# A change to a kernel

A Trainium2 kernel in raw Bass. Each change is traced through the code before it is run; then its result is given, and at the end why.

## The inputs

From the reference program:

~~~python
D_MODEL = 1024
BATCH = 1
SEQ = 512
DEPTH = 1
DEC_BATCH = 8
DEC_SEQ = 4
PAST_LEN = 4096
PAGE_SIZE = 128
W_MIX = 512
N_BRANCH = 4
RG_BLOCKS = 8
RG_BLOCK = W_MIX // RG_BLOCKS
RG_CONV = 4
RG_C = 8.0
CONF_CONV = 31
POOL_WINDOWS = (2, 4, 8, 16)
POOL_GROUPS = len(POOL_WINDOWS)
POOL_GW = W_MIX // POOL_GROUPS
POOL_BUF = max(POOL_WINDOWS) - 1
SC_CONV = 3
D_FF = -(-8 * D_MODEL // (3 * 256)) * 256
IN_COLS = 8 * W_MIX + N_BRANCH * D_MODEL
ALPHA = (2 * DEPTH) ** 0.25
BETA = (8 * DEPTH) ** -0.25
LN_EPS = 1e-5
kernel_name = "hybrid_rglru_conformer_pool_shortconv_decode_step"
~~~

The reference program's inputs, by name, type and shape:

~~~text
x_prompt: float32 [1, 512, 1024]
x_sample: float32 [8, 4, 1024]
state_rglru_h: float32 [1, 8, 512]
state_rglru_conv: float32 [1, 8, 3, 512]
state_conformer_conv: float32 [1, 8, 30, 512]
state_pool: float32 [1, 8, 15, 512]
state_shortconv: float32 [1, 8, 2, 512]
w_in: float32 [1, 1024, 8192]
rg_conv_w: float32 [1, 4, 512]
rg_conv_b: float32 [1, 512]
rg_w_a: float32 [1, 8, 64, 64]
rg_b_a: float32 [1, 512]
rg_w_x: float32 [1, 8, 64, 64]
rg_b_x: float32 [1, 512]
rg_lambda: float32 [1, 512]
cf_conv_w: float32 [1, 31, 512]
cf_conv_b: float32 [1, 512]
cf_ln_g: float32 [1, 512]
cf_ln_b: float32 [1, 512]
pool_w: float32 [1, 4, 128, 128]
pool_scale: float32 [1, 512]
sc_conv_w: float32 [1, 3, 512]
w_branch: float32 [1, 4, 512, 1024]
w_out: float32 [1, 1024, 1024]
ln1_g: float32 [1, 1024]
ln1_b: float32 [1, 1024]
w_ff_gate: float32 [1, 1024, 2816]
w_ff_up: float32 [1, 1024, 2816]
w_ff_down: float32 [1, 2816, 1024]
ln2_g: float32 [1, 1024]
ln2_b: float32 [1, 1024]
~~~

## The kernel

This version passes the check below. Parts that the changes do not touch are left out, as marked.

~~~python
from contextlib import ExitStack
import concourse.bass as bass
from concourse import mybir
F32 = mybir.dt.float32
F32R = mybir.dt.float32r
ALU = mybir.AluOpType
ACT = mybir.ActivationFunctionType
ds = bass.ds
P = 128
D = 1024
W = 512
SEQ = 512
B, T = 8, 4
NT = SEQ + B * T
HALF = NT // 2
FF = 2816
KD, KW, KF = D // P, W // P, FF // P
# ... lines 18 to 23 left out
GATE_COL = 8 * W
# ... lines 25 to 46 left out
class Chain:
# ... lines 48 to 50 left out
    def link(self, ins):
        ins.then_inc(self.sem, 1)
# ... lines 53 to 56 left out
    def enter(self, i, per):
        self.start += self.local if isinstance(self.base, int) else 0
# ... lines 59 to 66 left out
def build(nc, i_, o_):
    with ExitStack() as ctx:
        def sem(name):
            return ctx.enter_context(nc.semaphore(name))
        CH = NT * 4
# ... lines 72 to 95 left out
        ident = new("ident", [P, P], F32)
# ... lines 97 to 105 left out
        bn_mv = new("bn_mv", [P, SEQ // P + 1, 2], F32)
        bn_rs = new("bn_rs", [P, SEQ // P + 1, 2], F32)
# ... lines 108 to 110 left out
        S = [at(f"scr{j}", [P, NT], F32, at_s + j * CH) for j in range(4)]
# ... lines 112 to 128 left out
        b_std = at("b_std", [P, NT], F32, at_v)
        b_mean = at("b_mean", [P, NT], F32, at_u + 4 * CH)
        b_tmp = at("b_tmp", [P, NT], F32, at_s + 2 * CH)
# ... lines 132 to 160 left out
        h_rows = at("h_rows", [1 + B, W], F32, at_u + 4 * CH)
# ... lines 162 to 200 left out
        def nth(q, d, per=1):
            return q * per + d if isinstance(q, int) else q[0] * (2 * per) + (q[1] * per + d)
        def has(q, back):
            return not isinstance(q, int) or q >= back
        def landed(q):
            half = q // 2 if isinstance(q, int) else q[0] + q[1] // 2
            return half * 16 + 16 * (LANDED_Q + 1)
        def hidden(q):
            return q + 2 if isinstance(q, int) else q[0] * 2 + (q[1] + 2)
# ... lines 210 to 212 left out
        misc_tok = at("misc_tok", [M_ROWS, W], F32, at_i + 4 * D)
        conf_tok = at("conf_tok", [120, 2, W], F32, at_i + 4 * D + 4 * W)
        pool_tok = at("pool_tok", [120, W], F32, at_i + 4 * D + 12 * W)
        ln_tok = at("ln_tok", [32, P], F32, at_i + 4 * D + 16 * W)
        sm_raw = at("sm_raw", [P, 12, P], F32, at_i + 4 * D + 16 * W + 4 * P)
        assert at_i + 4 * D + 16 * W + 4 * P + 48 * P <= at_y + 6 * KW * CH
# ... lines 219 to 237 left out
        aux = ctx.enter_context(nc.psum_tensor("aux", [P, 4, 512], F32))
# ... lines 239 to 278 left out
        unit_done = sem("unit_done")
# ... lines 280 to 284 left out
        dve = sem("dve_steps")
# ... lines 286 to 294 left out
        bsq_ready, bvar_ready, bstd_ready, bnorm_ready, bsig_ready = map(
            sem, ("bsq_ready", "bvar_ready", "bstd_ready", "bnorm_ready", "bsig_ready"))
# ... lines 297 to 330 left out
        bn_var, bn_std, bn_scale = sem("bn_var"), sem("bn_std"), sem("bn_scale")
# ... lines 332 to 350 left out
        def _(sp):
            nc.disable_value_cache = True
            def unit(u, s, src):
                if not (isinstance(u, int) and u < RING):
                    sp.wait_ge(w_lo_ready, u - (RING - 1))
                sp.dma_start(raw[s][:, 0:src.shape[1], :], src).then_inc(raw_landed[s], 16)
            def in_col(idx, c):
                return w_in[:, :, ds(IN_ORDER[idx] * W + c * P, P)]
# ... lines 359 to 506 left out
        def _(pool):
            pool.memset(ident[:, :], 0.0).then_inc(consts, 1)
            pool.wait_ge(consts, 1)
            pool.affine_select(out=ident[:, :], in_=ident[:, :], compare_op=ALU.not_equal, fill=1.0,
# ... lines 511 to 518 left out
            pool.memset(bn_mv[:, :, :], 1.0).then_inc(bn_zero, 1)
# ... lines 520 to 635 left out
        def _(act):
            def hi(u, s):
                count = (u // RING) * 16 + 16 if isinstance(u, int) else u_quot(u, s)
                if isinstance(u, int) and u >= U_DOWN:
# ... lines 640 to 705 left out
            act.activation(bn_rs[:, 0:1, 0:1], ones[:, 0:1], ACT.Copy).then_inc(tails_taken, 1)
# ... lines 707 to 710 left out
            def pack_tails(c):
                act.wait_ge(cin_used, c + 2)
                act.wait_ge(ax_used, c + 2)
                for (buf, w, n0, n1) in ((glu_pad, PAD_B, 0, 240), (cin_pad, PAD_C, 240, 360),
                                         (ax_pad, PAD_A, 360, 384), (dch_pad, PAD_D, 384, 400)):
                    ins = act.activation(steps(packed[:, n0:n1]), sa(buf, w, T, w), ACT.Copy)
                ins.then_inc(rows_packed, 1)
# ... lines 718 to 766 left out
            def g_high(j):
                act.wait_ge(g_made_ready, j + 1)
                act.activation(g_made_hi[j][:, :, :], g_made[j][:, :, :], ACT.Copy).then_inc(g_hi_ready, 1)
            def gt_high(g, j):
                act.wait_ge((gt1_ready, gt2_ready, gt4_ready)[j], g + 1)
                if not (isinstance(g, int) and g == 0):
# ... lines 773 to 782 left out
            def gate_quad(q, i, last=False):
                u, g = i * 4 + (U_MIX + 16 * q), quad_of(q, i)
                first = isinstance(g, int) and g == 0
# ... lines 786 to 797 left out
                    gt_high(g + 1, 1)
                used(u, 0)
                act.wait_ge(gc11_ready, g + 1)
                act.activation(sig[0][:, 0:HALF], sig[0][:, 0:HALF], ACT.Sigmoid)
                if not last:
                    act.wait_ge(gt3_ready, g + 2)
                used(u + 1, 1)
                act.wait_ge(gc22_ready, g + 1)
                act.activation(sig[1][:, :], sig[1][:, :], ACT.Sigmoid).then_inc(tile_out[0], 1)
                if q == 2:
                    branch_high(i)
                used(u + 2, 2)
                act.wait_ge(gp4_done, g + 1)
                act.activation(sig[0][:, HALF:NT], main[:, 0, 0:HALF], ACT.Sigmoid).then_inc(tile_out[0], 1)
                if not last:
                    gt_high(g + 1, 2)
                used(u + 3, 3)
            def keep_states(c):
                act.wait_ge(scan_done, c + 1)
                act.activation(h_last[:, c, 0:1], S[3][:, SEQ - 1:SEQ], ACT.Copy)
                act.activation(h_last[:, c, 1:1 + B],
                               steps(S[3][:, SEQ:NT])[:, :, T - 1:T].rearrange("p b o -> p (b o)"),
                               ACT.Copy).then_inc(h_kept, 1)
                act.wait_ge(rec_ready, c + 1)
                act.activation(Y_A[:, c, :], S[2][:, :], ACT.Copy).then_inc(ya_hi_ready, 1)
            def pairs(q, i, tails=False, jobs=False, to_quads=False):
                u = i * 4 + (U_MIX + 16 * q)
                if to_quads:
                    gate(u, 0, 0)
                    keep_states(i)
                    act.wait_ge(unit_done, u + 3)
                    act.activation(halves(sig[1][:, :]), slot(0), ACT.Sigmoid).then_inc(tile_out[0], 1)
                    for j in range(2):
                        gt_high(0, j)
                    act.wait_ge(gt3_ready, 1)
                    used(u + 1, 1)
                    hi(u + 2 + RING, 2)
                    used(u + 3, 3)
                    return
                if tails:
                    pack_tails(KW - 1)
                gate(u, 0, 0)
                if jobs:
                    side(4 * (i - 1))
                if q == 0 and i == 3:
                    g_high(3)
                used(u + 1, 1)
                if jobs:
                    side(4 * (i - 1) + 1)
                if tails:
                    store_tails(KW - 1)
                if q == 0 and i == 2:
                    act.wait_ge(bvar_ready, 1)
                    act.activation(b_std[:, :], b_std[:, :], ACT.Sqrt).then_inc(bstd_ready, 1)
                if q == 1 and isinstance(i, int):
                    for c in range(KW):
                        branch_gate(c)
                gate(u + 2, 2, 1)
                if q == 1 and isinstance(i, int):
                    act.wait_ge(sqrt_ready, 2)
# ... lines 858 to 870 stand in the diff
            pairs(0, 0, tails=True)
            act.wait_ge(tile_out[1], U_MIX // 2 + 2)
            act.activation(bsq[:, :, :], bconv[:, :, :], ACT.Square).then_inc(bsq_ready, 1)
            act.wait_ge(tails_stored, 1 + 9 * 16 * KW)
            act.activation(agate[:, :, :], agate[:, :, :], ACT.Gelu_apprx_tanh).then_inc(gelu_ready, 1)
            for i in range(1, KD // 2):
                pairs(0, i, jobs=True)
            act.wait_ge(th_ready, KW)
            for j in (2, 3):
                act.wait_ge(spilled[j], 2 * 16)
            for c0, c1 in ((0, 1), (1, KW)):
                act.activation(sq_th[:, c0:c1, :], th[:, c0:c1, :], ACT.Sqrt, bias=1e-30).then_inc(sqrt_ready, 1)
            pairs(1, 0)
            with act.Fori(1, KD // 2 - 1) as i:
                pairs(1, i)
            pairs(1, KD // 2 - 1, to_quads=True)
            for i in range(KD // 2):
                gate_quad(2, i)
            act.wait_ge(h_turned, 1)
            act.activation(h_rows[:, :], aux[0:1 + B, 0, :], ACT.Copy).then_inc(h_copied, 1)
            with act.Fori(0, 3) as i:
                gate_quad(3, i)
            gate_quad(3, 3, last=True)
            def square(h, m):
                act.wait_ge(r_ready, h * KD + m + 1)
                part = merged[:, m, h * HALF:(h + 1) * HALF]
                if m == 0:
                    if h == 1:
                        act.wait_ge(acc_ready, 1)
                        act.wait_ge(sq_summed, KD - 2)
                    act.activation(sum_r, part, ACT.Copy)
                    act.activation(sum_q, part, ACT.Square).then_inc(rsq_ready, 1)
                    return
                if m == 1 and h == 1:
                    act.wait_ge(stat_done, 1)
                elif h * (KD - 2) + m - 2 > 0:
                    act.wait_ge(sq_summed, h * (KD - 2) + m - 2)
                act.activation(rsq[m % 2][:, :], part, ACT.Square).then_inc(rsq_ready, 1)
            def std(h):
                act.wait_ge(var_ready, h + 1)
                act.activation(norm_row[h][1], norm_row[h][1], ACT.Sqrt).then_inc(std_ready, 1)
            def affine(h, chunks):
                def part(buf, k):
                    return buf[:, k, h * HALF:(h + 1) * HALF]
                def x1_hi(k):
                    act.wait_ge(affine_ready, h * KD + k + 1)
                    act.activation(part(x_hi, k), part(merged, k), ACT.Copy).then_inc(x1_hi_ready, 1)
                for k in chunks:
                    act.wait_ge(norm_ready, h * KD + k + 1)
                    act.activation(part(merged, k), part(merged, k), ACT.Identity, scale=lnT[:, k:k + 1],
                                   bias=lnT[:, 8 + k:9 + k]).then_inc(affine_ready, 1)
                    if k > chunks[0]:
                        x1_hi(k - 1)
                x1_hi(chunks[-1])
            for m in range(KD):
                if m < RING:
                    act.wait_ge(raw_landed[m], ((U_OUT + RING) // RING) * 16 + 16)
                    act.wait_ge(unit_done, U_OUT)
                    act.activation(wx_hi[m][:, :, :], raw[m][:, :, :], ACT.Copy).then_inc(w_hi_ready, 1)
                square(0, m)
# ... lines 931 to 1065 left out
            act.activation(bn_rs[:, 0:1, 0:1], bn_mv[:, 0:1, 1:2], ACT.Sqrt, bias=EPS)
# ... lines 1067 to 1071 left out
            for n, (j0, j1, c0, c1) in enumerate(LAST):
                act.wait_ge(rows_turned, KD + n)
                ins = act.activation(r_tok[:, j0:j0 + 2, D - P:D],
                                     aux[:, 1 - n, 0:2 * P].rearrange("p (j n) -> p j n", j=2), ACT.Copy)
                if n == 0:
                    ins = act.activation(rs_tok[:, D - P:D], aux[0:B * T, 1, 2 * P:3 * P], ACT.Copy)
                ins.then_inc(rows_out, 1)
                act.wait_ge(bn_var, n + 1)
                act.activation(bn_rs[:, j0:j1, 0:1], bn_mv[:, j0:j1, 1:2], ACT.Sqrt, bias=EPS).then_inc(bn_std, 1)
                act.wait_ge(bn_scale, n + 1)
                for j, c in (((3, 0), (2, D // 2)), ((1, D // 2),))[n]:
                    t = r_tok[:, j, c:D]
                    act.activation(t, t, ACT.Identity, scale=bn_rs[:, j, 0:1], bias=bn_rs[:, j, 1:2])\
                       .then_inc(row_normed, 1)
        @block.tensor
        def _(pe):
            def passes(ps, pairs, last):
                n = len(pairs)
                for k, (wh, wl, xh, xl) in enumerate(pairs):
                    for j, (w, x) in enumerate(((wl, xh), (wh, xl), (wh, xh))):
                        for h in range(2):
                            mm = pe.matmul(ps[:, h, :], w, x[:, h * HALF:(h + 1) * HALF],
                                           start=(k == 0 and j == 0), stop=(last and k == n - 1 and j == 2))
                return mm
            def unit(u, s, xs, ps_slot, first=True, last=True, n0=0, ready=None):
                pe.wait_ge(w_lo_ready, u + 1)
                n = len(xs)
                for k, (xh, xl) in enumerate(xs):
                    if ready:
                        pe.wait_ge(ready, n0 + k + 1)
                    for j, (w, x) in enumerate(((w_lo, xh), (w_hi, xl), (w_hi, xh))):
                        for h in range(2):
                            ps = slot(ps_slot) if isinstance(ps_slot, int) else ps_slot
                            mm = pe.matmul(ps[:, h, :], w[s][:, k, :],
                                           x[:, h * HALF:(h + 1) * HALF],
                                           start=(first and k == 0 and j == 0),
                                           stop=(last and k == n - 1 and j == 2))
                mm.then_inc(unit_done, 1)
            pe.wait_ge(ident_ready, 1)
            for _ in range(8):
                pe.transpose(aux[:, 1, 0:P], ident[:, :], ident[:, :])
            pe.wait_ge(x_landed[4], 16)
            for k in range(KD):
                mm = pe.transpose(aux[:, 3, k * 32:k * 32 + 32], xs_tok[:, k * P:k * P + P],
                                  ident[0:32, 0:32])
            mm.then_inc(turned, 1)
            for _ in range(6):
                pe.transpose(aux[:, 1, 0:P], ident[:, :], ident[:, :])
            def turn_x(j):
                pe.wait_ge(x_landed[j], 16)
                h, n = j // 2, j % 2 * P
                for k in range(KD):
                    if j == 2 and k == KD - 2:
                        pe.wait_ge(x_lo_ready, 1)
                    mm = pe.transpose(turned_rows(h, k // 2)[:, k % 2, n:n + P], x_tok[:, j, k * P:k * P + P],
                                      ident[:, :])
                    if n and k % 2:
                        mm.then_inc(turned, 1)
            def first_unit(h, chunks):
                bank, cols = ((main[:, 0, 0:SPLIT], slice(0, SPLIT)),
                              (main[:, 1, 0:NT - SPLIT], slice(SPLIT, NT)))[h]
                for k in chunks:
                    pe.wait_ge(x_lo_ready, 4 * h + k // 2 + 2)
                    pe.wait_ge(*((first_lo_ready, 1) if k < KD // 2 else (w_lo_ready, 1)))
                    for t, (w, x) in enumerate(((w_lo, x_hi), (w_hi, x_lo), (w_hi, x_hi))):
                        mm = pe.matmul(bank, w[0][:, k, :], x[:, k, cols], start=(k == 0 and t == 0),
                                       stop=(k == KD - 1 and t == 2))
                return mm
            x_in = [(x_hi[:, k, :], x_lo[:, k, :]) for k in range(KD)]
# ... lines 1141 to 1148 stand in the diff
            first_unit(0, range(KD // 2, KD))
            first_unit(1, range(KD)).then_inc(unit_done, 1)
            unit(1, 1, x_in, 1)
            pe.wait_ge(small_landed, 16 * N_SMALL)
            for c in range(KW):
                pe.transpose(aux[:, 0, c * M_ROWS:(c + 1) * M_ROWS], misc_tok[:, c * P:c * P + P],
                             ident[0:M_ROWS, 0:M_ROWS])
            pe.transpose(aux[:, 0, KW * M_ROWS:KW * M_ROWS + 32], ln_tok[:, :], ident[0:32, 0:32])\
              .then_inc(turned, 1)
            for g in range(2):
                for c in range(2):
                    for half in range(2):
                        mm = pe.transpose(aux[:, 1 + g, c * 240 + half * 120:c * 240 + half * 120 + 120],
                                          conf_tok[:, half, (2 * g + c) * P:(2 * g + c + 1) * P],
                                          ident[0:120, 0:120])
                mm.then_inc(turned, 1)
            for c in range(KW):
                mm = pe.transpose(aux[:, 3, c * 120:c * 120 + 120], pool_tok[:, c * P:c * P + P],
                                  ident[0:120, 0:120])
            mm.then_inc(turned, 1)
            def turn_tails(c):
                pe.wait_ge(ax_used, c + 2)
                pe.wait_ge(tails_out, c + 1)
                for j, (buf, w) in enumerate(((ax_pad, PAD_A), (glu_pad, PAD_B), (cin_pad, PAD_C),
                                              (dch_pad, PAD_D))):
                    pe.transpose(aux[0:30, 1, j * P:j * P + P], buf[:, w + SEQ - 30:w + SEQ], ident[:, :])
                pe.wait_ge(rows_packed, c + 1)
                for j in range(3):
                    pe.transpose(aux[0:120, 0, j * P:j * P + P], packed[:, 120 * j:120 * j + 120], ident[:, :])
                pe.transpose(aux[0:40, 0, 3 * P:4 * P], packed[:, 360:400], ident[:, :])\
                  .then_inc(tails_taken, 1)
            with pe.Fori(0, KW - 1) as c:
                for idx in range(2, 8):
                    in_tile(idx, c)
                for idx in range(2):
                    in_tile(idx, c + 1)
                turn_tails(c)
            for idx in range(2, 8):
                in_tile(idx, KW - 1)
            def side(j):
                if j == 0:
                    pe.wait_ge(sm_lo_ready, 1)
                    pe.wait_ge(conf_done, KW)
                if j < KW:
                    c, t, src = j, 2 * KW + j, Y_C
                    pe.wait_ge(yc_made, c + 1)
                else:
                    c = (j - KW) // 2
                    t, src = ((j - KW) % 2) * KW + c, Y_A
                    pe.wait_ge(ax_used, c + 2)
                if j >= 2:
                    pe.wait_ge(side_out, j - 1)
                if j == KW:
                    pe.wait_ge(b_read, 1)
                passes(aslot(j % 2), [(sm_hi[:, t, :], sm_lo[:, t, :], src[:, c, :], src[:, KW + c, :])],
                       True).then_inc(side_done, 1)
            def b_sums():
                pe.wait_ge(bsq_summed, 1)
                for s, src in ((0, bsq[:, 1, :]), (1, bsq[:, 0, :])):
                    pe.wait_ge(side_out, KW - 1 + s)
# ... lines 1209 to 1241 left out
            def gate_quad(q, i, xs, branch_ready):
                u, g = i * 4 + (U_MIX + 16 * q), quad_of(q, i)
                t2_ = i * 2 + ((U_MIX + 16 * q) // 2 + 1)
                first = isinstance(g, int) and g == 0
# ... lines 1246 to 1273 left out
            for q in range(4):
                yq = (Y_D, Y_C, Y_A, Y_C)[q]
                xs = [(yq[:, k, :], yq[:, KW + k, :]) for k in range(KW)]
                if q == 3:
                    pe.wait_ge(h_kept, KW)
                    for c in range(KW):
                        mm = pe.transpose(aux[0:1 + B, 0, c * P:c * P + P], h_last[:, c, :], ident[:, :])
# ... lines 1281 to 1416 left out
            def turn_rows(m):
# ... lines 1418 to 1421 left out
                for j in range(NTILE):
                    pe.transpose(aux[:, m % 2, j * P:j * P + P], r[:, j * P:j * P + P], ident[:, :])
                pe.transpose(aux[0:B * T, 2 + m % 2, 0:P], r[:, SEQ:NT], ident[:, :]).then_inc(rows_turned, 1)
# ... lines 1425 to 1443 left out
            def turn_last(n):
# ... lines 1445 to 1447 left out
                for j in range(2):
                    mm = pe.transpose(aux[:, 1 - n, j * P:j * P + P], S[1][:, c0 + j * P:c0 + j * P + P], ident[:, :])
                if n == 0:
                    mm = pe.transpose(aux[0:B * T, 1, 2 * P:3 * P], S[1][:, SEQ:NT], ident[:, :])
                mm.then_inc(rows_turned, 1)
            pe.wait_ge(tile_out[1], T_DOWN + (KD - 1) // 2 + 1)
            for n, (j0, j1, c0, c1) in enumerate(LAST):
# ... lines 1455 to 1473 left out
        def _(ve):
# ... lines 1475 to 1639 left out
            def decay_start(c):
                s_d = S[0]
                if isinstance(c, int):
# ... lines 1643 to 1664 left out
                ve.tensor_tensor(s_b[:, :], s_x[:, :], agate[:, c, :], ALU.mult).then_inc(rec_ready, 1)
            def branch_low(c):
                s_b = S[2]
                ve.wait_ge(h_kept, c + 1)
                ve.wait_ge(ya_hi_ready, c + 1)
                ve.tensor_tensor(Y_A[:, c + KW, :], s_b[:, :], Y_A[:, c, :].bitcast(F32), ALU.subtract)\
                    .then_inc(ya_ready, 1)
                ve.wait_ge(ya_ready, c + 1)
            def statistics(n, mean, var, prod2, sem_out):
                ve.wait_ge(b_summed, 1)
                link(ve.tensor_scalar(halves(mean[:, :]), aslot(0), 1.0 / n, None, ALU.mult))
                after(ch.base + ch.local)
                ve.tensor_scalar(halves(var[:, :]), aslot(1), 1.0 / n, None, ALU.mult).then_inc(b_read, 1)
                after(link(ve.tensor_tensor(prod2[:, :], mean[:, :], mean[:, :], ALU.mult)))
                ve.wait_ge(b_read, 1)
                after(link(ve.tensor_tensor(var[:, :], var[:, :], prod2[:, :], ALU.subtract)))
                ve.tensor_scalar(var[:, :], var[:, :], 0.0, EPS, ALU.max, ALU.add).then_inc(sem_out, 1)
            ve.wait_ge(tails_taken, KW + 1)
            ve.wait_ge(yc_made, KW)
            KH_ = KD // 2
            def x_part(k0, h):
                part = (slice(None), slice(k0, k0 + KH_), slice(h * HALF, (h + 1) * HALF))
                return x_hi[part].bitcast(F32), x_lo[part].bitcast(F32)
            def g_sum(j, n0=0, n1=3):
                if j and n0 == 0:
                    ve.wait_ge(spilled[(0, 0, 0, 2)[j]], 2 * 16)
                t = g_made[j][:, :, :]
                kh, kl = (b[max(j - 1, 0)][:, :, :].bitcast(F32) for b in (g_made_hi, g_made_lo))
                (a11h, a11l), (a12h, a12l) = x_part(0, 0), x_part(KH_, 0)
                (a21h, a21l), (a22h, a22l) = x_part(0, 1), x_part(KH_, 1)
                steps_ = (((a21h, a22h, ALU.add), (t, a21l, ALU.add), (t, a22l, ALU.add)),
                          ((kl, kh, ALU.add), (t, a11h, ALU.subtract), (t, a11l, ALU.subtract)),
                          ((kl, kh, ALU.add), (a12h, t, ALU.subtract), (t, a12l, ALU.add)),
                          ((a11h, a21h, ALU.subtract), (t, a11l, ALU.add), (t, a21l, ALU.subtract)))[j]
                for n in range(n0, n1):
                    x, y_, op = steps_[n]
                    ins = ve.tensor_tensor(t, x, y_, op)
                    if n < 2:
                        after(link(ins))
                    else:
                        ins.then_inc(g_made_ready, 1)
            def g_low(j):
                ve.wait_ge(g_hi_ready, j + 1)
                ve.tensor_tensor(g_made_lo[j][:, :, :], g_made[j][:, :, :], g_made_hi[j][:, :, :].bitcast(F32),
                                 ALU.subtract).then_inc(g_lo_ready, 1)
                ve.wait_ge(g_lo_ready, j + 1)
            def branch_norm(i):
                t = bconv[:, i, :]
                after(link(ve.tensor_tensor(t, t, b_mean[:, :], ALU.subtract)))
                ve.tensor_tensor(t, t, b_std[:, :], ALU.mult).then_inc(bnorm_ready, 1)
            product(0, 0, 0)
            g_sum(0)
            product(0, 0, 1)
            softplus()
            g_low(0)
            product(0, 1, 0)
            g_sum(1)
            product(0, 1, 1)
            g_low(1)
            for c in range(KW):
                ve.wait_ge(yc_ready, c + 1)
# ... lines 1726 to 1736 stand in the diff
            product(0, 2, 1)
            branch_norm(0)
            branch_norm(1)
            g_sum(3)
            product(0, 3, 0)
            g_low(3)
            branch_norm(2)
            branch_norm(3)
            product(0, 3, 1)
            decay_start(0)
            gb11, gb21 = raw[0][:, 0:KH_, :], raw[0][:, KH_:KD, :]
            gb12, gb22 = raw[1][:, 0:KH_, :], raw[1][:, KH_:KD, :]
            def gt_two(g, u):
                for s_ in range(2):
                    ve.wait_ge(raw_landed[s_], u * 4 + 16)
                if not (isinstance(g, int) and g == 0):
                    ve.wait_ge(gp5_done, g)
                ve.tensor_tensor(gt[0][:, :, :], gb12, gb11, ALU.subtract).then_inc(gt1_ready, 1)
                ve.tensor_tensor(gb12, gb22, gb12, ALU.subtract).then_inc(gt3_ready, 1)
            def gt_third(g):
                ve.wait_ge(gt1_ready, g + 1)
                if not (isinstance(g, int) and g == 0):
                    ve.wait_ge(gp6_done, g)
                ve.tensor_tensor(gt[1][:, :, :], gb22, gt[0][:, :, :], ALU.subtract).then_inc(gt2_ready, 1)
            def gt_fourth(g):
                ve.wait_ge(gt2_ready, g + 1)
                if not (isinstance(g, int) and g == 0):
                    ve.wait_ge(gt_lo_ready, g * 3)
                ve.tensor_tensor(gt[2][:, :, :], gb21, gt[1][:, :, :], ALU.subtract).then_inc(gt4_ready, 1)
            def gt_low(g, j):
                ve.wait_ge(gt_hi_ready, g * 3 + (j + 1))
                ve.tensor_tensor(gt_lo[j][:, :, :], gt[j][:, :, :], gt_hi[j][:, :, :].bitcast(F32),
                                 ALU.subtract).then_inc(gt_lo_ready, 1)
            def branch_out(i):
                ve.wait_ge(byhi_ready, i + 1)
                ve.tensor_tensor(Y_C[:, i + KW, :], bconv[:, i, :], Y_C[:, i, :].bitcast(F32), ALU.subtract)\
                  .then_inc(yb_ready, 1)
            def w_low(u, s, n):
                ve.wait_ge(w_hi_ready, u + 1)
                ve.tensor_tensor(w_lo[s][:, 0:n, :], raw[s][:, 0:n, :], w_hi[s][:, 0:n, :].bitcast(F32),
                                 ALU.subtract).then_inc(w_lo_ready, 1)
            def gate_quad(q, i, last=False):
                u, g = i * 4 + (U_MIX + 16 * q), quad_of(q, i)
                w_low(u + 3, 3, KW)
# ... lines 1781 to 1786 stand in the diff
                ve.wait_ge(g_kept_1_ready, g + 1)
                ve.wait_ge(tile_out[1], i * 2 + ((U_MIX + 16 * q) // 2 + 1))
                ve.tensor_tensor(sig[0][:, 0:HALF], aux[:, 1, 0:HALF], g_kept_1[:, :], ALU.add)\
                  .then_inc(gc11_ready, 1)
                if not last:
                    gt_low(g + 1, 1)
                ve.wait_ge(gp3_done, g + 1)
                ve.wait_ge(g_kept_2_ready, g + 1)
                ve.tensor_tensor(sig[1][:, 0:HALF], main[:, 1, 0:HALF], g_kept_2[:, :], ALU.add)\
                  .then_inc(gc12_ready, 1)
                if not last:
                    w_low(u + 4, 0, 8)
                ve.wait_ge(unit_done, u + 2)
                ve.wait_ge(g_kept_5_ready, g + 1)
                ve.tensor_tensor(sig[1][:, HALF:NT], main[:, 0, 0:HALF], g_kept_5[:, :], ALU.add)\
                  .then_inc(gc22_ready, 1)
                if not last:
                    w_low(u + 5, 1, 8)
                if q == 2:
                    branch_out(i)
                if not last:
                    w_low(u + 6, 2, KW)
                product(q, i, 1, quad=True)
                if not last:
                    gt_low(g + 1, 2)
                product(q, i, 0, quad=True)
            def second_quarter(i):
                decay_and_input(i)
                product(1, i, 0)
                recurrence(i)
                decay_start(i + 1)
                branch_low(i)
                product(1, i, 1)
            ve.wait_ge(gelu_ready, 1)
            ve.wait_ge(sqrt_ready, 1)
            second_quarter(0)
            ch.flush()
            ve.wait_ge(sqrt_ready, 2)
            with ve.Fori(1, KD // 2 - 1) as i:
                ch.enter(i - 1, 2 + PER_REC)
                second_quarter(i)
            ch.leave(KD // 2 - 2)
            last_i = KD // 2 - 1
            decay_and_input(last_i)
            recurrence(last_i)
            gt_two(0, U_QUAD)
            branch_low(last_i)
            product(1, last_i, 0)
            gt_third(0)
            gt_fourth(0)
            gt_low(0, 0)
            gt_low(0, 1)
            ve.wait_ge(w_lo_ready, U_QUAD + 1)
# ... lines 1840 to 1846 stand in the diff
            with ve.Fori(0, 3) as i:
                ch.enter(i, 4)
                gate_quad(3, i)
            ch.leave(3)
            gate_quad(3, 3, last=True)
            ch.flush()
            def residual(m, u_done, t_val, n0, out):
                ve.wait_ge(unit_done, u_done)
                ve.scalar_tensor_tensor(halves(S[2][:, :]), halves(x_lo[:, m, :].bitcast(F32)), ALPHA,
                                        down_slot(m), ALU.mult, ALU.add).then_inc(tile_out[m % 2], 1)
                ve.wait_ge(tile_out[m % 2], t_val)
                ve.scalar_tensor_tensor(out, x_hi[:, m, :].bitcast(F32), ALPHA, S[2][:, :],
                                        ALU.mult, ALU.add).then_inc(r_ready, 1)
                ve.wait_ge(r_ready, n0 + m + 1)
            def residual_half(h, m):
                step, cols = h * KD + m, slice(h * HALF, (h + 1) * HALF)
                bank = main[:, step % 4, 0:HALF]
                ve.wait_ge((half_done, unit_done)[h], (0, U_OUT)[h] + m + 1)
                ve.scalar_tensor_tensor(bank, x_lo[:, m, cols].bitcast(F32), ALPHA, bank,
                                        ALU.mult, ALU.add).then_inc(half_out, 1)
                ve.wait_ge(half_out, step + 1)
                ve.scalar_tensor_tensor(merged[:, m, cols], x_hi[:, m, cols].bitcast(F32), ALPHA, bank,
                                        ALU.mult, ALU.add).then_inc(r_ready, 1)
                ve.wait_ge(r_ready, step + 1)
                if 1 <= m < KD - 1:
                    if m == 1:
                        ve.wait_ge(rsq_ready, h * KD + 1)
                    if m == KD - 2:
                        if h == 1:
                            ve.wait_ge(stat_done, 1)
                        ve.tensor_tensor(acc_r[:, :], sum_r, merged[:, m, cols], ALU.add).then_inc(acc_ready, 1)
                    else:
                        after(link(ve.tensor_tensor(sum_r, sum_r, merged[:, m, cols], ALU.add)))
            def add_square(h, m):
                ve.wait_ge(rsq_ready, h * KD + m + 1)
                out = acc_q[:, :] if m == KD - 2 else sum_q
                ve.tensor_tensor(out, sum_q, rsq[m % 2][:, :], ALU.add).then_inc(sq_summed, 1)
                ve.wait_ge(sq_summed, h * (KD - 2) + m)
            def half_statistics(h):
                ve.wait_ge(stat_done, h + 1)
                b0, b1 = norm_row[h]
                after(link(ve.tensor_scalar(mean_h[:, :], b0, 1.0 / D, None, ALU.mult)))
                after(link(ve.scalar_tensor_tensor(tmp_h[:, :], b0, 1.0 / D, mean_h[:, :], ALU.mult, ALU.mult)))
                after(link(ve.scalar_tensor_tensor(b1, b1, 1.0 / D, tmp_h[:, :], ALU.mult, ALU.subtract)))
                ve.tensor_scalar(b1, b1, 0.0, EPS, ALU.max, ALU.add).then_inc(var_ready, 1)
                after(link(ve.tensor_scalar(b0, b0, 1.0 / D, None, ALU.mult)))
            def inverse(h):
                ve.wait_ge(std_ready, h + 1)
                after(link(ve.reciprocal(norm_row[h][1], norm_row[h][1])))
            def normalise(h, chunks):
                def part(k):
                    return merged[:, k, h * HALF:(h + 1) * HALF]
                centred = link(ve.tensor_tensor(part(chunks[0]), part(chunks[0]), norm_row[h][0], ALU.subtract))
                for k in chunks:
                    now = centred
                    if k != chunks[-1]:
                        centred = link(ve.tensor_tensor(part(k + 1), part(k + 1), norm_row[h][0], ALU.subtract))
                    after(now)
                    ve.tensor_tensor(part(k), part(k), norm_row[h][1], ALU.mult).then_inc(norm_ready, 1)
            def halves_of(p):
                return (raw[2 * p][:, 0:KH, :], raw[2 * p + 1][:, 0:KH, :],
# ... lines 1908 to 2044 left out
                quad(q, q % 2, q - 1, q + 1)
            with ve.Fori(1, QUADS // 2 - 1) as i:
                for p in (1, 0):
                    o = 2 - p
                    quad((i, o), p, (i, o - 1), (i, o + 1))
            def hid_low(k):
                ve.wait_ge(hid_hi_ready, k + 1)
                ve.tensor_tensor(h_lo[:, k, :], hid[:, k, :], h_hi(k).bitcast(F32), ALU.subtract)\
                  .then_inc(hid_lo_ready, 1)
            last = QUADS - 1
            add_22(last - 1, 0)
            hidden_1(last - 1)
            hid_low(0)
            hid_low(1)
            hidden_2(last - 1)
            for k in range(2, 6):
                hid_low(k)
            add_11(last, 1)
            hid_low(6)
            add_12(last, 1)
            hid_low(7)
            add_22(last, 1)
            hidden_1(last)
            for k in range(KD, KD + 10):
                hid_low(k)
            hidden_2(last)
            for k in range(KD + 10, KF):
                hid_low(k)
            def row_statistics(m):
                ve.wait_ge(rows_out, m + 1)
                for j in range(NTILE):
                    link(ve.bn_stats(bn[:, j, m, :], r_tok[:, j, m * P:m * P + P]))
                link(ve.bn_stats(bn[0:B * T, NTILE, m, :], rs_tok[:, m * P:m * P + P]))
            for m in range(KD - 1):
                if m >= 2:
                    ve.wait_ge(rows_turned, m - 1)
                residual(m, U_DOWN + 3 * m + 3, T_DOWN + m // 2 + 2, 2 * KD, S[m % 2][:, :])
                if m >= 1:
                    row_statistics(m - 1)
            def residual_last(n):
                c0, c1 = LAST[n][2:]
                bank = main[:, 2 + n, 0:c1 - c0]
                ve.wait_ge(last_done, n + 1)
                ve.scalar_tensor_tensor(bank, x_lo[:, KD - 1, c0:c1].bitcast(F32), ALPHA, bank,
                                        ALU.mult, ALU.add).then_inc(last_out, 1)
                ve.wait_ge(last_out, n + 1)
                ve.scalar_tensor_tensor(S[1][:, c0:c1], x_hi[:, KD - 1, c0:c1].bitcast(F32), ALPHA, bank,
                                        ALU.mult, ALU.add).then_inc(r_ready, 1)
            def last_statistics(h, j0, j1):
                ve.wait_ge(rows_out, KD + h)
                for j in range(j0, j1):
                    q = P if j < NTILE else B * T
                    t = r_tok[:, j, D - P:D] if j < NTILE else rs_tok[:, D - P:D]
                    link(ve.bn_stats(bn[0:q, j, KD - 1, :], t))
                after(ch.base + ch.local)
                for j in range(j0, j1):
                    q = P if j < NTILE else B * T
                    ins = ve.bn_aggr(bn_mv[0:q, j, :], bn[0:q, j, :, :].rearrange("p k s -> p (k s)"))
                    if j < j1 - 1:
                        link(ins)
                ins.then_inc(bn_var, 1)
# ... lines 2106 to 2113 stand in the diff
                                                   ALU.subtract, ALU.mult)))
            def finish(t, q, j, cols):
                ve.scalar_tensor_tensor(t, t, bn_rs[0:q, j, 0:1], b_ps[0:q, cols], ALU.mult, ALU.add)\
                  .then_inc(rows_ready, 1)
            left = slice(0, D // 2)
            ve.wait_ge(rows_turned, KD - 2)
            row_statistics(KD - 2)
            residual_last(0)
            ve.wait_ge(bn_zero, 1)
            last_statistics(0, 2, NTILE + 1)
            last_scale(0, 2, NTILE + 1)
            ve.wait_ge(vecs_copied, 2)
            weigh(rs_tok[:, :], B * T, NTILE, slice(0, D))
            finish(rs_tok[:, :], B * T, NTILE, slice(0, D))
            weigh(r_tok[:, 2, left], P, 2, left)
            residual_last(1)
            finish(r_tok[:, 2, left], P, 2, left)
            last_statistics(1, 0, 2)
            ve.wait_ge(bn_var, 2)
            weigh(r_tok[:, 0, left], P, 0, left)
            last_scale(1, 0, 2)
            right = slice(D // 2, D)
            weigh(r_tok[:, 0, right], P, 0, right)
            finish(r_tok[:, 0, :], P, 0, slice(0, D))
            weigh(r_tok[:, 1, left], P, 1, left)
            finish(r_tok[:, 1, left], P, 1, left)
N_SMALL = 21
PER_REC = 8
PER_B = 4
_INS = ["x_prompt", "x_sample", "state_rglru_h", "state_rglru_conv", "state_conformer_conv", "state_pool",
        "state_shortconv", "w_in", "rg_conv_w", "rg_conv_b", "rg_w_a", "rg_b_a", "rg_w_x", "rg_b_x",
        "rg_lambda", "cf_conv_w", "cf_conv_b", "cf_ln_g", "cf_ln_b", "pool_w", "pool_scale", "sc_conv_w",
        "w_branch", "w_out", "ln1_g", "ln1_b", "w_ff_gate", "w_ff_up", "w_ff_down", "ln2_g", "ln2_b"]
_OUTS = [("y_prompt", (1, SEQ, D)), ("y_sample", (B, T, D)),
         ("prompt_h", (1, 1, W)), ("prompt_rgc", (1, 1, 3, W)), ("prompt_cf", (1, 1, 30, W)),
         ("prompt_pool", (1, 1, 15, W)), ("prompt_sc", (1, 1, 2, W)),
         ("sample_h", (1, B, W)), ("sample_rgc", (1, B, 3, W)), ("sample_cf", (1, B, 30, W)),
         ("sample_pool", (1, B, 15, W)), ("sample_sc", (1, B, 2, W))]
def kernel(**inputs):
    import numpy as _np
    import concourse.bacc as _bacc
    from concourse.bass_utils import run_bass_kernel_spmd as _run
    nc = _bacc.Bacc("TRN2", target_bir_lowering=False, num_devices=1, dynamic_dma_scratch_size=1024)
    arrays, ins, outs = {}, {}, {}
    for name in _INS:
        a = _np.ascontiguousarray(inputs[name])
        arrays[f"in_{name}"] = a
        ins[name] = nc.dram_tensor(f"in_{name}", a.shape, mybir.dt.from_np(a.dtype), kind="ExternalInput").ap()
    for name, shape in _OUTS:
        outs[name] = nc.dram_tensor(f"out_{name}", shape, F32, kind="ExternalOutput").ap()
    build(nc, ins, outs)
    r = _run(nc, [arrays], core_ids=[0])
    return tuple(r.results[0][f"out_{name}"] for name, _ in _OUTS)
~~~

## The check

Each version is built for the chip and then run in the instruction-level simulator with its race detector on. The run must end, and the outputs must be finite and agree with the reference within bounds. A version can fail by a data race, a semaphore race, a deadlock, NaN or inf, wrong values, a read of memory that it has not written, or a refusal by the build. The simulator fills memory that was never written with NaN and refuses most reads of bytes that still belong to an earlier tile.

## Change 1, to the kernel above

~~~diff
--- before.py
+++ after.py
@@ -858,13 +858,15 @@
                     act.activation(th[:, 2:KW, :], th[:, 2:KW, :], ACT.Identity, bias=1.0).then_inc(one_th_ready, 1)
                 if q == 1:
                     keep_states(i)
-                if q == 0 and i < 3:
+                if q == 0 and i == 0:
                     g_high(i)
                 if jobs:
                     side(4 * (i - 1) + 2)
                 used(u + 3, 3)
                 if jobs:
                     side(4 * (i - 1) + 3)
+                if q == 0 and 0 < i < 3:
+                    g_high(i)
             act.wait_ge(lam_ready, 1)
             act.activation(spv[:, 1, :], spv[:, 0, :], ACT.Exp).then_inc(z_ready, 1)
             act.activation(bn_rs[:, 1:2, 0:1], ones[:, 0:1], ACT.Sigmoid)
@@ -1141,8 +1143,13 @@
             def in_tile(idx, c):
                 pe.wait_ge(tile_out[idx % 2], c * 4 + (idx // 2 + 1))
                 unit(c * 8 + idx, idx % RING, x_in, idx % 2)
+            def warm(n):
+                for _ in range(n):
+                    pe.transpose(aux[:, 1, 0:P], ident[:, :], ident[:, :])
             turn_x(0)
+            warm(3)
             turn_x(1)
+            warm(5)
             first_unit(0, range(0, KD // 2))
             turn_x(2)
             turn_x(3)
@@ -1726,11 +1733,10 @@
                 ve.tensor_tensor(Y_C[:, c + KW, :], pool_t[:, c, :], Y_C[:, c, :].bitcast(F32),
                                  ALU.subtract).then_inc(yc_split, 1)
             ve.wait_ge(yc_split, KW)
-            g_sum(2, 0, 1)
             statistics(W, b_mean, b_std, b_tmp, bvar_ready)
             ve.wait_ge(spilled[1], 2 * 16)
             product(0, 2, 0)
-            g_sum(2, 1, 3)
+            g_sum(2)
             ve.wait_ge(bstd_ready, 1)
             after(link(ve.reciprocal(b_std[:, :], b_std[:, :])))
             g_low(2)
@@ -1781,6 +1787,8 @@
                 if not last:
                     gt_two(g + 1, u + 4)
                     gt_third(g + 1)
+                    if isinstance(g, int) and g == 0:
+                        gt_low(0, 2)
                     gt_fourth(g + 1)
                     gt_low(g + 1, 0)
                 ve.wait_ge(unit_done, u + 1)
@@ -1840,7 +1848,6 @@
             w_low(U_QUAD + 1, 1, 8)
             product(1, last_i, 1)
             w_low(U_QUAD + 2, 2, KW)
-            gt_low(0, 2)
             for i in range(KD // 2):
                 gate_quad(2, i)
             ch.flush()
@@ -2106,8 +2113,10 @@
             def last_scale(h, j0, j1):
                 ve.wait_ge(bn_std, h + 1)
                 after(link(ve.reciprocal(bn_rs[:, j0:j1, 0:1], bn_rs[:, j0:j1, 0:1])))
-                ve.scalar_tensor_tensor(bn_rs[:, j0:j1, 1:2], bn_mv[:, j0:j1, 0:1], -1.0,
-                                        bn_rs[:, j0:j1, 0:1], ALU.mult, ALU.mult).then_inc(bn_scale, 1)
+                for j in ((2, 3), (1,))[h]:
+                    ins = ve.tensor_scalar(bn_rs[:, j, 1:2], bn_mv[:, j, 0:1], bn_rs[:, j, 0:1], -1.0,
+                                           ALU.mult, ALU.mult)
+                ins.then_inc(bn_scale, 1)
                 ve.wait_ge(bn_scale, h + 1)
             def weigh(t, q, j, cols):
                 after(link(ve.scalar_tensor_tensor(t, t, bn_mv[0:q, j, 0:1], g_ps[0:q, cols],
~~~

### Trace

1. The diff, hunk by hunk.
 - ACT `pairs`: for q=0, i=1 and i=2, `g_high(i)` moves behind `used(u + 3, 3)` and `side(4*(i-1)+3)`. Touches `g_made_hi`, `g_made_ready`, `g_hi_ready`.
 - PE: `warm(3)` and `warm(5)` write `aux[:, 1, 0:P]` around `turn_x(1)`; no semaphore.
 - DVE: `g_sum(2, 0, 1)` goes, and `g_sum(2)` replaces `g_sum(2, 1, 3)` after `product(0, 2, 0)`.
 - DVE `gate_quad`: `gt_low(0, 2)` is added between `gt_third(g+1)` and `gt_fourth(g+1)` for g=0.
 - DVE: the same call before the quads goes.
 - DVE `last_scale`: one `scalar_tensor_tensor` over j0:j1 becomes `tensor_scalar` for j=2,3 (h=0) or j=1 (h=1).

2. `g_high`, i=1. Can it deadlock? DVE order is `product(0,1,0)`, `g_sum(1)`, `product(0,1,1)`, `g_low(1)`; `g_low(1)` waits `g_hi_ready` 2. ACT now first passes `side(2)`, `used(u+3)`, `side(3)`. Both DVE products of i=1 precede `g_low(1)`, so the slot reads that free PE's banks are not behind the new wait. PE `side(3)` waits `yc_made` 4 and `side_out` 2; DVE already required `yc_made` KW before the products. `b_sums` needs `side_out` 3 and 4, and `statistics` is behind `g_low(1)`, but PE side 4 (`b_read` 1) is i=2 work. One possible loop would be ACT `side(3)` waiting on `yc_split`, which DVE raises after `g_low(1)`. ACT's `side` body is left out, so this is not closed by a line; `pool_t[:, c]` and `Y_C[:, c]` have their own column per c, which gives no need for such a wait.

3. `g_high`, i=2. DVE order is now `statistics`, `product(0,2,0)`, `g_sum(2)`, the `bstd_ready` wait, `g_low(2)`, `product(0,2,1)`. ACT waits `bvar_ready` 1 and raises `bstd_ready` before `gate(u+2)`, so `bstd_ready` does not depend on `g_high(2)`. `g_high(2)` waits `g_made_ready` 3, raised by `g_sum(2)` ahead of the `bstd` wait. `used(u+3, 3)` concerns unit u+3 in PSUM slot 1, whose previous tile is released by `product(0,2,0)`, ahead of `g_low(2)`. PE `side(7)` has c=1 and waits `ax_used` 3 and `side_out` 6; neither needs `product(0,2,1)`. `g_high(3)` comes in pairs(0,3), after `g_high(2)`, so the increments of `g_hi_ready` keep their order 1, 2, 3, 4.

4. `g_sum(2)`. Is a wait lost? With j=2 and n0=0 it still executes `spilled[0]` 32, and `g_sum(1)` already took that wait, so `statistics` loses nothing. Step n=0 reads `g_made_lo[1]` and `g_made_hi[1]`, complete through `g_low(1)`'s own wait on `g_lo_ready` 2. Links: one plus one before, two now; `statistics` uses `ch.base + ch.local`, which follows the count. Steps 0 and 1 are each followed by `after(link(...))`, so in-place reads of `t` are ordered.

5. PE warm-up. Does it overwrite a bank holding turned x? `turned_rows` is left out. The printed lines constrain it: `turn_x(2)` waits only `x_lo_ready` 1 before k=6, which matches the sample rows in `aux` bank 3, so h=1, pair 3 is `aux` bank 3. `first_unit(0)` writes `main` bank 0 after `x_lo_ready` 2, which matches h=0, pair 0 draining from `main` bank 0; `first_unit(1)` uses `main` bank 1 after `x_lo_ready` 6. The consistent map is h=0 in the four `main` banks and h=1 in the four `aux` banks. Then `aux` bank 1 holds nothing live until `turn_x(2)`, k=2, later on the same queue. The Trainium skill (PSUM page) states that matmuls start and complete in program order, so the PE writes do not cross. No other engine reads or writes `aux` bank 1 in that span, so no bank collision arises. `ident` was waited for by `ident_ready` 1. The map is an inference, not a printed line.

6. `gt_low(0, 2)`. Who needs `gt_lo_ready` 3? `gt_fourth(1)` waits `gt_lo_ready` 3; the new call sits just before it, so the count is 3 there. Then `gt_low(1, 0)` makes 4. Order of increments is unchanged.

7. Can `gt_two(1)` or `gt_third(1)`, now ahead of it, need the third low part? They wait `gp5_done` 1 and `gp6_done` 1, products of `gt[0]` and `gt[1]`, whose lows exist (count 2). The product using `gt[2]` is gp4: ACT takes `gt_high(g+1, 2)` after `gp4_done`, and reads gp4's result from `main[:, 0, 0:HALF]`, the bank DVE still reads for `gc22_ready` later in the same quad. So gp4 finishes after `gc22_ready`, hence after the moved call. PE's waits at lines 1246 to 1273 are left out. `raw_landed` for u+4 and u+5 waits through SP on `w_lo_ready` U_QUAD+1 and U_QUAD+2, both met by then.

8. Data of `gt_low(0, 2)`: it reads `gt[2]` and `gt_hi[2]`. `gt[2]` is overwritten only by `gt_fourth(1)`, next on DVE and behind the `gt_lo_ready` 3 wait. `gt_hi[2]` is overwritten by `gt_high(1, 2)`, behind `gp4_done` 1. `gt_hi_ready` 3 comes from ACT; its place is left out, but the earlier placement was before any DVE quad work, so it cannot depend on DVE's part of quad 0. For q=3 g is 4 or more or not an int 0, so the call occurs once, at q=2, i=0.

9. `last_scale`. Who reads column 1 of `bn_rs`? ACT's final loop uses j=3 and j=2 for n=0, and j=1 for n=1. `finish` reads only column 0, and `weigh` reads `bn_mv`. So columns j=0 and j=4 have no reader. The value is mean * rs * -1, the same as before. Operands: [P,1] tensor, [P,1] fp32 pointer scalar and an immediate, all SBUF from partition 0; legal on VectorE.

10. Ordering in it: column 0 is settled by `after(link(reciprocal))`. For h=0 only j=3 increments `bn_scale`; is j=2 visible to ACT? VectorE's queue is strict FIFO, and its page says that a next op does not start until the pipe is empty, calling this no fence for data. At `bn_scale` 1 the j=3 op has completed, having started behind j=2's flush. The same structure carries `bn_mv` j=2: its increment goes to `dve`, while ACT waits on `bn_var` from the last `bn_aggr`. The two new ops write different elements and read none of each other's.

11. Weighing. In the printed lines no moved wait has its producer behind it, and no stale or unwritten read appears. The riskiest new access is the warm-up into `aux` bank 1, closed by the bank map implied by `x_lo_ready` waits in `turn_x` and `first_unit`; next is ACT's hidden `side` body. Neither shows a fault, so the forecast is a pass.

Verdict before the run: it passes the check (chance of passing: 83 in 100).

### Result

The version failed with a data race.

~~~text
RaceCondition: Single-core race (core 0)
READ(g_made_lo1_119) without proper synchronization with prior op WRITE(merged_75) which is DVE instruction #301, but this READ is only synchronized with DVE instructions through #299.
Prior Instruction I-7800 : DVE TensorTensor wait:S[unit_done]>=42 out=[dt.float32@merged_75_set+2176:[[4352, 128], [1, 544]]] in=[dt.float32@main_set+1024:[[2048, 128], [512, 2], [1, 272]], dt.float32@sig0_91_set:[[544, 128], [1, 544]]] op=AluOpType.mult  update:S[tile_out1]++1
Current Instruction I-7802 : DVE TensorTensor wait:S[spilled0]>=32 out=[dt.float32@g_made2_116_set:[[1088, 128], [1, 1088]]] in=[dt.float32@g_made_lo1_119_set:[[1088, 128], [1, 1088]], dt.float32@g_made_hi1_123_set:[[1088, 128], [1, 1088]]] op=AluOpType.add  update:S[dve_steps]++1
~~~

## Trying a fix

Both instructions are DVE's. I-7802 is step 0 of `g_sum(2)`: it adds `g_made_lo[1]` and `g_made_hi[1]` into `g_made[2]`. I-7800 belongs to `product(0, 2, 0)` and writes 544 elements of `merged` from 2176 = 4 * 544, which is chunk 4. The reported conflict means that this chunk shares bytes with `g_made_lo[1]`. Replacing `g_sum(2, 0, 1)` before the product by a whole `g_sum(2)` behind it set the fault off. Another wait would only deliver overwritten data; step 0 has to precede the product. It can still follow `statistics`: that call already ran before the `spilled[1]` wait, which likely protects the same tiles until they are saved. Steps 1 and 2 do not read those tiles and stay behind the product. `g_sum(3)` already precedes `product(0, 3, 0)`.

~~~diff
--- before.py
+++ after.py
@@ -1735,7 +1735,8 @@
             ve.wait_ge(yc_split, KW)
             statistics(W, b_mean, b_std, b_tmp, bvar_ready)
+            g_sum(2, 0, 1)
             ve.wait_ge(spilled[1], 2 * 16)
             product(0, 2, 0)
-            g_sum(2)
+            g_sum(2, 1, 3)
             ve.wait_ge(bstd_ready, 1)
             after(link(ve.reciprocal(b_std[:, :], b_std[:, :])))
~~~

Step 0 now reads both tiles before chunk 4 is written, and `after(link(ins))` completes it before the product. The link total stays two, and `g_sum(1)` already took the `spilled[0]` wait, so no new stall arises. One risk is that `statistics` writes bytes of those tiles; its old place before the `spilled[1]` wait speaks against that. Later hunks, above all `gt_low(0, 2)` with its hidden PE waits, could still hide a second fault. A pass is likely. Chance of passing: 83 in 100.

The patched version passed the check.

The run confirms the order: step 0 of `g_sum(2)` reads pair 1 before `product(0, 2, 0)` writes, and `statistics` may precede it. The patch cures the fault; it gives up only running step 0 behind the product. The sharing of bytes and the chunk that the product writes were read from the message, since the allocation and the body of `product` are left out. The other hunks passed together, none tested alone, and the patched version was not run on a chip.

## Why change 1 failed

The rule that decides the case comes from the message and the code: an operand must be read before the write that reuses its bytes, and a wait placed after that write cannot bring the operand back. Before the change, `g_sum(2, 0, 1)` stood ahead of `product(0, 2, 0)`, and its `after(link(ins))` completed the read before the overwrite. A chip would be harmed too: in the failing order the product's values stand, or are being written, in the shared bytes when step 0 reads them.

The trace in hindsight. Step 4 went wrong. It opened with "Is a wait lost?", checked `spilled[0]` and the link count, and closed on in-place reads of `t`. It named `g_made_lo[1]` and `g_made_hi[1]`, but checked only that `g_low(1)` had completed them. It did not ask whether their bytes were still intact behind the product now placed in front.

The printed code gave the warning: the text before the change split `g_sum(2, 0, 1)` from `g_sum(2, 1, 3)`, with `statistics`, `ve.wait_ge(spilled[1], 2 * 16)` and `product(0, 2, 0)` between them, and only the first part reads pair 1.

Step 11's "no stale or unwritten read appears" falls with it, and so does its forecast; it ranked the warm-up and ACT's `side` body as the main risks and left out the moved read. Step 10 leaned on the pipe flush for visibility of j=2, although it noted itself that the VectorE page denies the flush that role. That page also says that a next op that is not held starts earlier, and the operands of these two ops all start in one quadrant, so the j=3 op need not have started behind j=2's flush. The check accepted the same `last_scale` lines in the patched version, which settles nothing about the chip.

To carry over. When a change moves a read past a write, on the same engine or on another, list every operand of the moved step and ask whether the step it passes reuses those bytes, perhaps under another name; a wait on a buffer's spill just before a write is a hint that the write may reuse that buffer.
